# A change to a kernel

A Trainium2 kernel in raw Bass. Each change is traced through the code before it is run; then its result is given, and at the end why.

## The inputs

From the reference program:

~~~python
D_MODEL = 1024
BATCH = 1
SEQ = 512
DEPTH = 2
DEC_BATCH = 8
DEC_SEQ = 1
PAST_LEN = 1024
PAGE_SIZE = 128
N_MIXERS = 2
N_GLA_LAYERS = (DEPTH + 1) // 2
N_NSA_LAYERS = DEPTH // 2
D_FF = 4 * D_MODEL
EPS = 1e-6
GLA_HEADS = 4
GLA_DK_TOT = D_MODEL // 2
GLA_DV_TOT = D_MODEL
GLA_DK = GLA_DK_TOT // GLA_HEADS
GLA_DV = GLA_DV_TOT // GLA_HEADS
GLA_GATE_RANK = 16
GLA_TAU = 16.0
GLA_CHUNK = 64
GLA_IN = 2 * GLA_DK_TOT + 2 * GLA_DV_TOT + GLA_GATE_RANK
NSA_HEADS = 16
NSA_KV_HEADS = 4
NSA_GROUP = NSA_HEADS // NSA_KV_HEADS
HEAD_DIM = D_MODEL // NSA_HEADS
NSA_QD = NSA_HEADS * HEAD_DIM
NSA_KVD = NSA_KV_HEADS * HEAD_DIM
NSA_IN = NSA_QD + 6 * NSA_KVD + 3 * NSA_HEADS
L_CMP = 32
CMP_STRIDE = 16
CMP_HIDDEN = 4 * HEAD_DIM
L_SLC = 64
SLC_RATIO = L_SLC // CMP_STRIDE
N_SEL = 16
WINDOW = 512
NSA_QBLOCK = 64
ROT_DIM = HEAD_DIM // 4
ROPE_THETA = 500000.0
kernel_name = 'gla_nsa_hybrid_step'
~~~

The reference program's inputs, by name, type and shape:

~~~text
x_prompt: float32 [1, 512, 1024]
x_sample: float32 [8, 1, 1024]
state_gla: float32 [1, 8, 4, 128, 256]
cache_k_cmp: float32 [1, 80, 128, 4, 64]
cache_v_cmp: float32 [1, 80, 128, 4, 64]
cache_k_slc: float32 [1, 80, 128, 4, 64]
cache_v_slc: float32 [1, 80, 128, 4, 64]
cache_k_win: float32 [1, 8, 512, 4, 64]
cache_v_win: float32 [1, 8, 512, 4, 64]
page_table: int32 [8, 8]
norm_mix: float32 [2, 1024]
norm_mlp: float32 [2, 1024]
mlp_up: float32 [2, 1024, 4096]
mlp_down: float32 [2, 4096, 1024]
gla_w_in: float32 [1, 1024, 3088]
gla_w_gate2: float32 [1, 16, 512]
gla_b_gate: float32 [1, 512]
gla_g_out: float32 [1, 256]
gla_w_out: float32 [1, 1024, 1024]
nsa_w_in: float32 [1, 1024, 2608]
nsa_b_gate: float32 [1, 48]
nsa_g_q: float32 [1, 64]
nsa_g_k: float32 [1, 3, 64]
nsa_g_kcmp: float32 [1, 64]
nsa_cmp_pe: float32 [1, 2, 32, 64]
nsa_cmp_w1: float32 [1, 2, 32, 64, 256]
nsa_cmp_b1: float32 [1, 2, 256]
nsa_cmp_w2: float32 [1, 2, 256, 64]
nsa_w_out: float32 [1, 1024, 1024]
~~~

## The kernel

This version passes the check below. Parts that the changes do not touch are left out, as marked.

~~~python
import numpy as np
import concourse.bass as bass
from concourse import mybir
from contextlib import ExitStack
F32 = mybir.dt.float32
F32R = mybir.dt.float32r
BF16 = mybir.dt.bfloat16
I32 = mybir.dt.int32
ALU = mybir.AluOpType
ACT = mybir.ActivationFunctionType
AX = mybir.AxisListType
D = 1024
NP = 512
NS = 8
# ... lines 15 to 19 left out
TT = NP // 128
# ... lines 21 to 27 left out
HD = 64
KV, GQ = 4, 4
# ... lines 30 to 32 left out
CS = 16
# ... lines 34 to 38 left out
HH = PAST // CS
# ... lines 40 to 42 left out
PST = 5
# ... lines 44 to 48 left out
PANELS = 4
BLOCKS = 2 * DC
# ... lines 51 to 69 left out
def trunk(nc, ins, outs):
    ctx = ExitStack()
    with ctx:
# ... lines 73 to 174 left out
        kvt = carve("kvt", 5 * 12 * 128).rearrange("p (t n) -> p t n", t=5)
# ... lines 176 to 198 left out
        rows16 = [cols("hT", 0, 4096), W(0, 4096)]
# ... lines 200 to 202 left out
        xt_raw = [cols("lq", 768 * b, 768) for b in range(2)]
        ws_raw = [cols("lq", 1536 + 256 * b, 256) for b in range(2)]
        xt_high = [part(f"xt_high{b}", at["kvt"][0] + 1536 * 2 * b, 768) for b in range(3)]
        xt_rest = [part(f"xt_rest{b}", start, 768)
                   for b, start in enumerate((at["kvt"][0] + 1536, at["kvt"][0] + 1536 * 3, wk + 4352))]
        xt_part = [xt_high, xt_rest]
        st2 = W(10 * T, 1024).rearrange("p (s n) -> p s n", s=2)
        hid = W(10 * T + 1024, 1024).rearrange("p (c m n) -> p c m n", c=2, n=HH)
# ... lines 211 to 260 left out
        full = [sem(f"full{s}") for s in range(4)] + [sem("full_out_bank"), sem("full_cmp_bank")]
# ... lines 262 to 319 left out
        nsa_small_in = sem("nsa_small_in")
# ... lines 321 to 330 left out
        kv_out = sem("kv_out")
        cmp_out = sem("cmp_out")
# ... lines 333 to 335 left out
        rows_in = [sem(f"rows_in{p}") for p in range(2)]
        st_copied = sem("st_copied")
        xt_odd_high_ready, xt_dif_rest_ready = sem("xt_odd_high_ready"), sem("xt_dif_rest_ready")
# ... lines 339 to 357 left out
        full_mm = sem("full_mm")
# ... lines 359 to 379 left out
        def product(name, s):
            assert name not in turn
            turn[name] = (s, count[s])
            count[s] += 1
# ... lines 384 to 409 left out
        for what, n in GLA_STEPS:
# ... lines 411 to 418 left out
        chunks = [("kv", j) for j in KV_FIRST] + [("q", c) for c in range(DC)] + [("kv", j) for j in KV_LAST]
        kv_turned = {j: n + 1 for n, j in enumerate(KV_FIRST + KV_LAST)}
        is_roped = [kind == "q" or j in ROPED for kind, j in chunks]
        turned = [sum(is_roped[:n]) for n in range(len(chunks) + 1)]
        def steps():
            for n in range(len(chunks) + 3):
                if n < len(chunks):
                    yield "z", n
                if 0 <= n - 2 < len(chunks) and is_roped[n - 2]:
                    yield "sw", n - 2
                if 0 <= n - 1 < len(chunks) and is_roped[n - 1]:
                    yield "nm", n - 1
                if n >= len(chunks) and n < len(chunks) + 2:
                    yield ("gt", "gates")[n - len(chunks)], 0
                if 0 <= n - 3 < len(chunks) and chunks[n - 3][0] == "kv":
                    yield "tok", n - 3
# ... lines 435 to 471 stand in the diff
                n_act += 1
                copied[r, sp] = n_act
# ... lines 474 to 479 stand in the diff
                split_into[r, sp] = (n_act, n_dve)
            elif what == "g" and r % 5 < 4:
                n_hid += 2
            elif what == "ge":
                n_hid += 1
                hid_count[r] = n_hid
        def middle_bank(r):
            return slot[2 + r % 2][:, 1, :]
        def tokens_of(r):
            return (512, 768) if r % 5 < 4 else (128, 128)
        for what, r, sp in compression_steps():
# ... lines 491 to 497 stand in the diff
                product((what, r), 3)
        UNITS = DC * 2 * TT
        GROUPS = UNITS // 8
        def attention_steps():
            yield "prep", 0
            yield "rest", 0
            yield "cs", 0
            yield "cw", 0
            for u in range(UNITS + LAG + 1):
                j = u // 8 + 1
                if u < UNITS:
                    yield "s", u
                if u % 8 == 1 and j < GROUPS:
                    yield "prep", j
# ... lines 512 to 526 left out
        for what, n in attention_steps():
# ... lines 528 to 551 left out
        def where(name, i=None, n=0):
            if i is None:
                return turn[name]
            slots, base, per = turn[name]
            s = n % len(slots)
            return slots[s], i * per + (base[s] + n // len(slots))
        def claim(eng, name, i=None, n=0):
            s, k = where(name, i, n)
            if not isinstance(k, int) or k > 0:
                eng.wait_ge(free[s], k)
            return slot[s], full[s]
        def await_product(eng, name, i=None, n=0):
            s, k = where(name, i, n)
            eng.wait_ge(full[s], k + 1)
# ... lines 566 to 576 left out
        KV_OUT, CMP_OUT = 16 * 6, 16 * 6
# ... lines 578 to 597 left out
        def _(sp):
# ... lines 599 to 637 left out
            def rows_out(i):
                sp.wait_ge(kvt_ready, kv_turned[2 * i + 1])
                for o, src in ((4 + 2 * i, kvt[:, 0:TT, 256 * i:256 * i + 256]),
                               (5 + 2 * i, kvt[0:NS, TT, 256 * i:256 * i + 256])):
                    if o % 2 == 0:
                        dst = outs[o].rearrange("l o (t p) k d -> p (l o t) (k d)", p=128)
                    else:
                        dst = outs[o].rearrange("l b o k d -> (l b) (o k d)")
                    sp.dma_start(dst, src).then_inc(cmp_out if i < 3 else kv_out, 16)
            load_tiles(TILE_FF0, 16)
            for t in range(TILE_NSA_IN, TILE_NSA_OUT):
                load_tile(t, t % 2)
                if t == TILE_NSA_IN + 1:
                    sp.wait_ge(x_ready, X_FF0)
                    sp.dma_start(wgate.rearrange("p c n -> p (c n)"), ins["wgate"]).then_inc(nsa_small_in, 16)
                    sp.dma_start(w2.rearrange("p k c n -> p (k c n)"), ins["w2"]).then_inc(nsa_small_in, 16)
                    sp.dma_start(pages, ins["pages"]).then_inc(nsa_small_in, 16)
# ... lines 655 to 660 stand in the diff
                    sp.wait_ge(tile_used[1], (TILE_NSA_OUT - 1) // 2)
                else:
                    sp.wait_ge(w1_sum_rest_ready, 24)
                    sp.wait_ge(pe_sum_ready, 1)
                sp.dma_start(w1.rearrange("p j n -> p (j n)"), ins["w1"][kv, :, :]).then_inc(w1_in, 16)
# ... lines 666 to 677 stand in the diff
                sp.wait_ge(full[n % 2], where(("s", n))[1] + 1)
            for g in range(2):
                win_load("k_win", g, win_keys[g], win_in[2])
            sp.wait_ge(no_ready, GROUPS)
# ... lines 682 to 696 left out
        def _(pool):
# ... lines 698 to 715 left out
            def gla_weights_rest(n):
# ... lines 717 to 719 left out
                nc.gpsimd.tensor_tensor(gw_rest2[:, t % 2, :, columns], ring[:, t % 2, :, columns], high.bitcast(F32),
                                        ALU.subtract).then_inc(gw_rest_ready, 1)
# ... lines 722 to 731 left out
            def out_weights_rest(n):
                s, columns = (TILE_GLA_OUT + n // 4) % 2, slice(128 * (n % 4), 128 * (n % 4) + 128)
                pool.wait_ge(ow_high_ready, n + 1)
                nc.gpsimd.tensor_tensor(gw_rest2[:, s, :, columns], ring[:, s, :, columns],
                                        go_high_w[n % 4][:, :, :].bitcast(F32), ALU.subtract).then_inc(ow_rest_ready, 1)
# ... lines 737 to 741 left out
            for what, n in GLA_STEPS:
                if what == "db":
                    decay_keys(n)
                elif what == "st":
                    pool.wait_ge(st_ready, n + 1)
                    pool.dma_start(outs[2].rearrange("l b h k v -> (l b h) k v")[n, :, :],
                                   sT[:, n % 2, TT - 1, :]).then_inc(gs_out[n % 2], 16)
                elif what == "nr":
# ... lines 750 to 757 left out
            for n in range(1, DC):
                out_weights_rest(n)
            def gather(dst, cache, g, s):
                pool.indirect_dma_start(out=dst, out_offset=None, in_=ins[cache],
# ... lines 762 to 772 stand in the diff
                    nc.gpsimd.tensor_tensor(pw_part[0][1][:, :, 0:48], wgate, pw_part[0][0][:, :, 0:48].bitcast(F32),
                                            ALU.subtract).then_inc(pw_rest_ready, 1)
                    return
                t = TILE_NSA_IN + n // 4
                high, rest = projection_parts(n)
                nc.gpsimd.tensor_tensor(rest[:, :, :], ring[:, t % 2, :, 128 * (n % 4):128 * (n % 4) + 128],
                                        high[:, :, :].bitcast(F32), ALU.subtract).then_inc(pw_rest_ready, 1)
# ... lines 780 to 785 left out
            for c in range(DC // 2):
                pool.wait_ge(mixed_high_ready, DC + c + 1)
                nc.gpsimd.tensor_tensor(u_part[1][:, c, :], hT[:, c, :], u_part[0][:, c, :].bitcast(F32),
                                        ALU.subtract).then_inc(mixed_rest_ready[0], 1)
            for what, n in steps():
                if what == "z" and n + 2 <= len(chunks):
                    projection_rest(n + 2)
                    if n == 6:
# ... lines 794 to 796 left out
                        rows_load(0)
                elif what == "sw":
                    pool.wait_ge(full[where(("sw", n))[0]], where(("sw", n))[1] + 1)
# ... lines 800 to 828 stand in the diff
                for a in range(2):
                    rows = pst[:, n % PST, a, 0:w]
                    last = nc.gpsimd.tensor_scalar(rows, rows, small[:, 8 * (n % 4) + 6 + a:8 * (n % 4) + 7 + a], None, ALU.mult)
                last.then_inc(p_ready, 1)
            pool.wait_ge(full_mm, 80)
            for what, n in attention_steps():
                if what == "prep":
# ... lines 836 to 838 left out
                    if n == GROUPS - 2:
                        gather(slc_rows[0], "k_slc", 0, slc_in[0])
                    elif n == GROUPS - 1:
                        pool.wait_ge(w1_in, 48)
                        gather(slc_rows[1], "k_slc", 1, slc_in[1])
# ... lines 844 to 847 left out
            pool.wait_ge(full[1], where(("s", UNITS - 1))[1] + 1)
            pool.wait_ge(full[0], where(("s", UNITS - 2))[1] + 1)
# ... lines 850 to 856 left out
            nc.gpsimd.memset(cols("nq", 0, (CS + RT + 2) * 128), 0.0).then_inc(prob_zero, 1)
# ... lines 858 to 860 left out
            for n in range(DC):
                s, columns = (TILE_NSA_OUT + n // 4) % 2, slice(128 * (n % 4), 128 * (n % 4) + 128)
                pool.wait_ge(ow_high_ready, DC + n + 1)
                nc.gpsimd.tensor_tensor(gw_rest2[:, s, :, columns], ring[:, s, :, columns],
                                        no_high_w[n % 4][:, :, :].bitcast(F32), ALU.subtract).then_inc(ow_rest_ready, 1)
            pool.wait_ge(y_ready, 2 * DC)
            pool.dma_start(outs[0].rearrange("o (t p) n -> p (o t) n", p=128), yout).then_inc(y_out, 16)
            pool.dma_start(outs[1].rearrange("b o n -> b (o n)"), youts).then_inc(y_out, 16)
# ... lines 869 to 871 left out
            pool.wait_ge(kv_out, KV_OUT)
# ... lines 873 to 875 left out
        def _(act):
# ... lines 877 to 904 left out
            for c in range(DC):
# ... lines 906 to 910 left out
                if c == 4:
                    act.wait_ge(gla_small_in, 48)
                    nc.scalar.activation(wgr_part[0][:, :, :], wgr, ACT.Copy).then_inc(wgr_high_ready, 1)
# ... lines 914 to 918 left out
            for n in range(GH):
                act.wait_ge(full[where(("gq", n))[0]], where(("gq", n))[1] + 1)
# ... lines 921 to 927 left out
            for n in range(GH):
                act.wait_ge(full[where(("gk", n))[0]], where(("gk", n))[1] + 1)
# ... lines 930 to 944 left out
            for n in range(20):
# ... lines 946 to 949 left out
                rows = 128 if t < TT else NS
# ... lines 951 to 1056 left out
            def projection_high(n):
# ... lines 1058 to 1066 left out
                nc.scalar.activation(projection_parts(n)[0][:, :, :], ring[:, t % 2, :, 128 * (n % 4):128 * (n % 4) + 128],
                                     ACT.Copy).then_inc(pw_high_ready, 1)
            def nsa_out_weights_high(n):
                nc.scalar.activation(no_high_w[n % 4][:, :, :], ring[:, (TILE_NSA_OUT + n // 4) % 2, :,
                                                                    128 * (n % 4):128 * (n % 4) + 128],
                                     ACT.Copy).then_inc(ow_high_ready, 1)
            def feed_forward(layer, x_before):
                base = TILE_FF1 if layer else TILE_FF0
                def weights_high(i, k):
# ... lines 1076 to 1078 left out
                    nc.scalar.activation(w_part[k % 4][0][:, :, :], ring[:, s, :, 128 * (k % 4):128 * (k % 4) + 128],
                                         ACT.Copy).then_inc(w_high_ready, 1)
# ... lines 1081 to 1083 left out
                else:
                    act.wait_ge(kv_out, KV_OUT)
                for c in range(DC):
# ... lines 1087 to 1096 left out
                    nc.scalar.activation(h_part[0][:, c, :], gx2[:, c % 2, :], ACT.Copy).then_inc(h_high_ready, 1)
# ... lines 1098 to 1100 left out
                def panel(i, last):
                    for n in range(BLOCKS):
                        ps, fr = await_product(act, ("ff", layer), i, n)
                        done = i * DC + (PANELS * DC * layer + n + 1)
                        if n < DC:
# ... lines 1106 to 1108 left out
                            act.wait_ge(relu_ready, done)
# ... lines 1110 to 1114 left out
                        if n < DC:
                            act.wait_ge(usq_ready, done)
# ... lines 1117 to 1125 left out
            for c in range(DC):
                act.wait_ge(h_ready, DC + c + 1)
                nc.scalar.activation(u_part[0][:, c, :], hT[:, c, :], ACT.Copy).then_inc(mixed_high_ready, 1)
# ... lines 1129 to 1137 left out
            for n, (kind, j) in enumerate(chunks):
# ... lines 1139 to 1143 left out
                nc.scalar.activation(halves(z4[:, n % 4, :]), tok(ps), ACT.Copy).then_inc(z_ready, 1)
# ... lines 1145 to 1153 left out
            nc.scalar.activation(halves(z4[0:48, 0, :]), tok(ps)[0:48, :, :], ACT.Copy).then_inc(z_ready, 1)
# ... lines 1155 to 1159 left out
            for what, r, sp in compression_steps():
                kv, g = r // 5, r % 5
                rows_turned = (8 if g < 4 else 2) * HH
                if what == "x":
                    if g == 0:
                        if sp == 0:
                            act.wait_ge(w1_in, 16 * (kv + 2))
# ... lines 1167 to 1186 stand in the diff
                        act.wait_ge(xt_odd_high_ready, copied[r, sp])
                    act.sem_inc(free[where(("xt2", r, sp))[0]], 1)
# ... lines 1189 to 1195 stand in the diff
                        act.wait_ge(full[3], where(("c", r - 1))[1] + 1)
                    middle = middle_bank(r).rearrange("p (c j) -> p c j", c=2)
                    nc.scalar.activation(hid.rearrange("p c m n -> p c (m n)").rearrange("p c (j x) -> p c j x", x=2),
                                         middle.unsqueeze(3).to_broadcast([128, 2, 256, 2]), ACT.Copy).then_inc(hid_ready, 1)
                elif what == "ge":
                    ps, fr = await_product(act, ("hid", r))
                    act.wait_ge(bias_ready, kv + 1)
                    if g < 4:
                        act.wait_ge(hid_ready, hid_count[r] - 1)
                        act.sem_inc(fr, 1)
                    else:
                        act.wait_ge(full[3], where(("c", r - 1))[1] + 1)
                    for c in range(2):
                        h2 = hid[:, c, :, :].rearrange("p m n -> p (m n)")[:, 0:rows_turned]
# ... lines 1210 to 1212 left out
                    if g == 4:
                        act.wait_ge(hid_ready, hid_count[r])
# ... lines 1215 to 1224 left out
                elif what == "cn":
                    ps, fr = await_product(act, ("cn", r))
# ... lines 1227 to 1243 left out
            for what, n in exps_behind():
                if what == "prep":
                    p, t = n // 4, n % 4
                    q = slice(128 * t, 128 * t + 128)
                    if n == 0:
                        act.wait_ge(full_mm, 80)
# ... lines 1250 to 1252 left out
                    for e in range(2):
                        for half in (e, 1 - e):
                            nc.scalar.activation(ks_high[e][64 * half:64 * half + 64, p, :, q],
                                                 nk[64 * e:64 * e + 64, p::2, q], ACT.Copy).then_inc(ks_high_ready, 1)
# ... lines 1257 to 1259 left out
                elif what == "s":
# ... lines 1261 to 1265 left out
                    if n >= PST:
                        act.wait_ge(full[2], where(("t", n - PST))[1] + 1)
# ... lines 1268 to 1274 left out
                elif what == "t":
                    t = unit(n)[1]
                    ps, fr = await_product(act, ("t", n))
                    if n == 0:
                        act.wait_ge(kv_out, KV_OUT)
                        act.wait_ge(cmp_out, CMP_OUT)
                    if n >= 4:
                        act.wait_ge(pv_done, n // 2 - 1)
                    nc.scalar.activation(ptt[n % 4][:, 0:t + 1, :, :].rearrange("p k a q -> p a k q"),
                                         ps[:, :, 0:128 * (t + 1)].rearrange("p a (k q) -> p a k q", q=128),
                                         ACT.Copy).then_inc(pt_ready, 1)
                    act.wait_ge(pt_ready, n + 1)
                    act.sem_inc(fr, 1)
                elif what == "ct":
# ... lines 1289 to 1291 left out
                    nc.scalar.activation(pct[:, n % 2, :, :], ps[:, 0, 0:256].rearrange("p (e q) -> p e q", e=2),
                                         ACT.Copy).then_inc(pct_ready, 1)
# ... lines 1294 to 1342 left out
        def _(dve):
# ... lines 1344 to 1555 left out
            def weights_rest(layer, i, k):
                base = TILE_FF1 if layer else TILE_FF0
                s = (base + k // 4) % 2
                done = i * BLOCKS + (PANELS * BLOCKS * layer + k + 1)
# ... lines 1560 to 1562 left out
                if k % 4 == 3:
                    dve.wait_ge(w_rest_ready, done)
                    dve.sem_inc(tile_used[s], 1)
            def feed_forward(layer, before):
# ... lines 1567 to 1570 left out
                def panel(i, last):
                    for n in range(BLOCKS):
                        ps, fr = await_product(dve, ("ff", layer), i, n)
                        if n < DC:
                            u = usq2[:, n % 2, :]
                            done = i * DC + (PANELS * DC * layer + n + 1)
                            dve.wait_ge(relu_ready, done)
# ... lines 1578 to 1587 left out
                        if n < DC:
                            dve.wait_ge(u_high_ready, done)
                            nc.vector.tensor_tensor(u_part[1][:, n, :], u, u_part[0][:, n, :].bitcast(F32),
                                                    ALU.subtract).then_inc(u_rest_ready, 1)
# ... lines 1592 to 1599 left out
            for c in range(DC // 2, DC):
                dve.wait_ge(mixed_high_ready, DC + c + 1)
                nc.vector.tensor_tensor(u_part[1][:, c, :], hT[:, c, :], u_part[0][:, c, :].bitcast(F32),
                                        ALU.subtract).then_inc(mixed_rest_ready[1], 1)
# ... lines 1604 to 1606 left out
            dve.wait_ge(nsa_small_in, 48)
# ... lines 1608 to 1620 left out
            for what, n in steps():
# ... lines 1622 to 1636 left out
                elif what == "tok":
                    ps, fr = await_product(dve, ("tok", n))
                    nc.vector.tensor_copy(kvt[:, 0:TT, 128 * j:128 * j + 128], ps[:, 0, :].rearrange("p (t n) -> p t n", t=TT))
                    nc.vector.tensor_copy(kvt[0:NS, TT, 128 * j:128 * j + 128], ps[0:NS, 1, 0:128]).then_inc(kvt_ready, 1)
# ... lines 1641 to 1649 left out
            for x in xt_raw:
                link(nc.vector.tensor_copy(x[:, 766:768], cols("zerosb", 0, 2)))
            dve.wait_ge(cmp_out, CMP_OUT)
            link(nc.vector.memset(kcz, 0.0))
            for what, r, sp in compression_steps():
                kv, g = r // 5, r % 5
# ... lines 1656 to 1660 left out
                    dve.wait_ge(bias_ready, r + 1)
                    dve.sem_inc(fr, 1)
                elif what == "x":
                    if g == 0:
# ... lines 1665 to 1672 stand in the diff
                            if j == 0:
                                if of:
                                    dve.wait_ge(bias_ready, 1)
                                ins_ = nc.vector.tensor_scalar(pe_sum, w1[:, j, :], column, None, ALU.mult)
                            else:
                                ins_ = nc.vector.scalar_tensor_tensor(pe_sum, w1[:, j, :], column, pe_sum, ALU.mult, ALU.add)
                            link(ins_)
                        if sp == (6 if r == 1 else 7):
                            dve.sem_inc(pe_sum_ready, 1)
# ... lines 1682 to 1690 stand in the diff
                        nc.vector.tensor_tensor(w1_part[1][:, sp::8, :], w1[:, sp::8, :],
                                                w1_part[0][:, sp::8, :].bitcast(F32), ALU.subtract).then_inc(w1_sum_rest_ready, 1)
                        dve.wait_ge(w1_high_ready, 16 * kv + 2 * sp + 2)
# ... lines 1694 to 1711 stand in the diff
                elif what == "cn":
                    w = 252 if g < 4 else 2 * NBP
                    reciprocal_root(kcr[:, 0:w])
                    for p in range(2):
# ... lines 1716 to 1725 left out
                elif what == "c" and kv == 1:
# ... lines 1727 to 1744 left out
            for what, n in attention_steps():
                if what == "prep":
                    p, t, x = n // 4, n % 4, n % 2
                    q = slice(128 * t, 128 * t + 128)
                    if n == 0:
                        dve.wait_ge(full_mm, 80)
                    elif n >= 2:
                        dve.wait_ge(full[1], where(("s", 8 * n - 9))[1] + 1)
                        dve.wait_ge(full[0], where(("s", 8 * n - 10))[1] + 1)
# ... lines 1754 to 1757 left out
                    for e in range(2):
                        own, other = slice(64 * e, 64 * e + 64), slice(64 - 64 * e, 128 - 64 * e)
                        nc.vector.tensor_tensor(qs[other, x, e, :, :], nq[own, 4 * p:4 * p + 4, q],
                                                qs[own, x, e, :, :].bitcast(F32), ALU.subtract).then_inc(qk_ready, 1)
                elif what == "rest":
# ... lines 1763 to 1765 left out
                    for e in range(2):
                        own = slice(64 * e, 64 * e + 64)
                        nc.vector.tensor_tensor(ks_rest[e][own, p, :, q], nk[own, p::2, q],
                                                ks_high[e][own, p, :, q].bitcast(F32), ALU.subtract).then_inc(qk_ready, 1)
                elif what == "cs":
# ... lines 1771 to 1776 left out
                    if n:
                        dve.wait_ge(full[CMP_BANK], where(("ct", n - 1))[1] + 1)
                    nc.vector.tensor_tensor(pcs, sc, spread(cw[0]), ALU.subtract).then_inc(c_diff, 1)
# ... lines 1780 to 1913 left out
        def _(pe):
# ... lines 1915 to 1977 left out
            for n in range(20):
# ... lines 1979 to 1981 left out
                rows = 128 if t < TT else NS
# ... lines 1983 to 2105 left out
            for what, n in steps():
# ... lines 2107 to 2126 left out
                elif what == "gates":
                    pe.wait_ge(z_ready, len(chunks) + 1)
                    ps, fu = claim(pe, ("gates", 0))
                    for t in range(5):
                        rows = 128 if t < TT else NS
                        last = nc.tensor.transpose(ps[0:rows, 0, 48 * t:48 * t + 48], z4[0:48, 0, 128 * t:128 * t + rows],
                                                   ident[0:48, 0:48])
                    last.then_inc(fu, 1)
                else:
                    if is_roped[n]:
                        pe.wait_ge(roped, turned[n] + 1)
                    pe.wait_ge(z_ready, n + 1)
                    src = nk[:, {4: 0, 5: 1, 8: 2, 9: 3}[j], :] if j in (4, 5, 8, 9) else z4[:, n % 4, :]
                    ps, fu = claim(pe, ("tok", n))
# ... lines 2141 to 2146 stand in the diff
                hr = nr // seqs
                w = seqs * nb
                if what == "pb":
                    pe.wait_ge(pe_sum_ready, r + 1)
                    ps, fu = claim(pe, ("pb", r))
                    for c in range(2):
                        last = mm(ps[:, 0, c:c + 1], pe_sum[:, 128 * c:128 * c + 128], C("tri")[:, 127:128],
# ... lines 2154 to 2174 stand in the diff
                            last = mm(psh[:, 0, 0:256], xt_part[xp][b][:, half:half + 128],
                                      w1_part[wp][:, 8 * half + sp, :], start=sp == 0 and half == 0 and wp == xp,
                                      stop=sp == 7 and half == 1 and wp == 1)
                    elif what == "ma":
                        for c in range(2):
                            for half in range(2):
                                for wp, xp in terms:
                                    last = mm(psh[:, c, 256 * half:256 * half + 256],
# ... lines 2183 to 2186 left out
                    else:
                        for c in range(2):
                            for wp, xp in terms:
                                last = mm(middle_bank(r)[:, 256 * c:256 * c + 256], ws_part[wp][:, sp, 128 * c:128 * c + 128],
                                          xt_part[xp][b][:, 0:256], start=sp == 0 and c == 0 and wp == xp,
# ... lines 2192 to 2199 stand in the diff
                    pe.wait_ge(hid_rows_ready, kv + 1)
                    for c in range(2):
                        last = nc.tensor.transpose(slot[s][:, 1, 128 * c:128 * c + 128], hid_rows[:, 128 * c:128 * c + 128], ident)
                    last.then_inc(full[s], 1)
                elif what == "c":
                    hid_of = lambda c: hid[:, c, :, :].rearrange("p m n -> p (m n)")[:, 0:KV * nr]\
                        .rearrange("p (m n) -> p m n", n=hr)
                    pe.wait_ge(hid_ready, hid_count[r])
                    ps, fu = claim(pe, ("c", r))
                    if kv == 0:
                        for h in range(KV):
# ... lines 2211 to 2303 left out
            def turn_keys(m):
# ... lines 2305 to 2313 left out
                src = (win_keys[g] if half == 2 else slc_rows[g]).rearrange("q (s x) -> q s x", x=256)
# ... lines 2315 to 2446 left out
def kernel(**inputs):
# ... lines 2448 to 2472 left out
    rows16 = lambda c: c[0].reshape(-1, CS * KV * HD)
# ... lines 2474 to 2499 left out
    outs = [nc.dram_tensor(f"out_{i:02d}", s, F32, kind="ExternalOutput").ap() for i, s in enumerate(shapes)]
# ... lines 2501 to 2503 left out
~~~

## The check

Each version is built for the chip and then run in the instruction-level simulator with its race detector on. The run must end, and the outputs must be finite and agree with the reference within bounds. A version can fail by a data race, a semaphore race, a deadlock, NaN or inf, wrong values, a read of memory that it has not written, or a refusal by the build. The simulator fills memory that was never written with NaN and refuses most reads of bytes that still belong to an earlier tile.

## Change 1, to the kernel above

~~~diff
--- before.py
+++ after.py
@@ -435,37 +435,52 @@
         product(("ms", 2), 2)
         for what, n in steps():
             product((what, n), {"z": n % 2, "nm": 2, "sw": 3, "tok": 3, "gt": 0, "gates": 1}[what])
+        def group_places(full, prompt):
+            for sp in range(3):
+                yield full, sp
+            for sp in range(5):
+                yield prompt, sp
+                yield full, 3 + sp
+            for sp in range(5, 8):
+                yield prompt, sp
+        PLACES = [(r, sp) for r in range(3) for sp in range(8)] + list(group_places(3, 4)) + \
+                 [(r, sp) for r in range(5, 8) for sp in range(8)] + list(group_places(8, 9))
+        place = {at_: i for i, at_ in enumerate(PLACES)}
+        CACHED = [0, 1, 2, 3, 5, 6, 7, 8]
         def compression_steps():
             def tail(what, r):
                 if what != "cn" or r < 5:
                     yield what, r, 0
-            tails = {10: [(0, "g")], 16: [(0, "ge")], 18: [(0, "c"), (1, "g")], 20: [(0, "cn")],
-                     19: [(1, "ge")], 22: [(1, "c")], 24: [(1, "cn")]}
-            for done in range(2, 9):
-                for sp, what in ((2, "g"), (3, "ge"), (4, "c"), (6, "cn")):
-                    tails[8 * done + 8 + sp] = [(done, what)]
-            for i in range(80):
-                r, sp = i // 8, i % 8
+            tails = {10: [(0, "g")], 16: [(0, "ge")], 18: [(0, "c"), (1, "g")], 19: [(1, "ge")], 20: [(0, "cn")],
+                     22: [(1, "c")], 24: [(1, "cn")], 26: [(2, "g")], 27: [(2, "ge")], 28: [(2, "c")], 30: [(2, "cn")],
+                     40: [(3, "g")], 41: [(3, "ge")], 42: [(3, "c"), (4, "hc")], 44: [(3, "cn"), (4, "ht")],
+                     45: [(4, "ge")], 46: [(4, "c")], 48: [(4, "cn")], 50: [(5, "g")], 51: [(5, "ge")], 52: [(5, "c")],
+                     58: [(6, "g")], 59: [(6, "ge")], 60: [(6, "c")], 66: [(7, "g")], 67: [(7, "ge")], 68: [(7, "c")],
+                     79: [(8, "g")]}
+            for i, (r, sp) in enumerate(PLACES):
                 yield "x", r, sp
+                if i + 1 < len(PLACES) and PLACES[i + 1][0] % 5 == 4:
+                    yield "st", *PLACES[i + 1]
                 if i:
-                    yield "xs", (i - 1) // 8, (i - 1) % 8
+                    yield "xs", *PLACES[i - 1]
                 if i >= 2:
-                    yield "ma", (i - 2) // 8, (i - 2) % 8
-                if (r, sp) in ((1, 7), (6, 1)):
+                    yield "ma", *PLACES[i - 2]
+                if i in (15, 49):
                     yield "pb", r // 5, 0
-                if r == 5 and sp == 2:
-                    yield "ht", 4, 0
                 for done, what in tails.get(i, ()):
                     yield from tail(what, done)
                 if i >= 2:
-                    yield "mb", (i - 2) // 8, (i - 2) % 8
+                    yield "mb", *PLACES[i - 2]
             yield "xs", 9, 7
-            for sp in (6, 7):
-                yield "ma", 9, sp
-                yield "mb", 9, sp
-            for what in ("ht", "ge", "c"):
+            yield "ma", 9, 6
+            yield "mb", 9, 6
+            yield "ge", 8, 0
+            yield "ma", 9, 7
+            yield "c", 8, 0
+            yield "mb", 9, 7
+            for what in ("hc", "ht", "ge", "c"):
                 yield what, 9, 0
-        copied, split_from, split_into, hid_count = {}, {}, {}, {}
+        copied, split_from, split_into, hid_count, st_count = {}, {}, {}, {}, {}
         n_act = n_dve = n_hid = 0
         for what, r, sp in compression_steps():
             if what == "x":
@@ -474,6 +489,9 @@
                 if r % 5 < 4:
                     n_dve += 1
                     split_from[r, sp] = n_dve
+            elif what == "st":
+                n_act += 1
+                st_count[r, sp] = n_act
             elif what == "xs":
                 n_act += 1
                 n_dve += 1
@@ -491,7 +509,7 @@
             if what == "pb":
                 product(("pb", r), 2)
             elif what == "x":
-                product(("xt2", r, sp), 2 + sp % 2)
+                product(("xt2", r, sp), 2 + place[r, sp] % 2)
             elif what == "ma" and sp == 0:
                 product(("hid", r), r % 2)
             elif what in ("c", "cn"):
@@ -655,6 +673,10 @@
                     sp.dma_start(x_rows, xT.rearrange("p c t -> p (c t)")).then_inc(w1_in, 16)
                 for i in {TILE_NSA_OUT - 2: (0, 1, 2), TILE_NSA_OUT - 1: (4,)}.get(t, ()):
                     rows_out(i)
+            def prompt_rows(kv):
+                src = outs[4 + 2 * kv].rearrange("l o (n q t) k d -> q (l o n) t (k d)", q=4, t=4)
+                for q in range(4):
+                    sp.dma_start(kvt[32 * q:32 * q + 32, 0:4, 1024:1280], src[q, :, :, :]).then_inc(nsa_small_in, 16)
             assert (TILE_NSA_OUT - 1) % 2 == 0
             for kv in range(2):
                 if kv == 0:
@@ -666,12 +688,17 @@
                 if kv == 0:
                     rows_out(3)
                     rows_out(5)
+                    sp.wait_ge(kv_out, KV_OUT)
+                    sp.wait_ge(cmp_out, CMP_OUT)
+                    prompt_rows(0)
             sp.wait_ge(gates_ready, 1)
             for o in range(2):
                 sp.dma_start(gate_rows[o, :, :, :].rearrange("p g x -> g p x"),
                              gates[o:NS:2, TT, :].rearrange("b (p x) -> b p x", p=2)).then_inc(gates_saved, 16)
             sp.wait_ge(gates_saved, 32)
             sp.dma_start(gs, gate_rows[:, :, :, :].rearrange("o p g (h j) -> (o p g h) j", j=3)).then_inc(gs_in, 16)
+            sp.wait_ge(xt_odd_high_ready, st_count[4, 7])
+            prompt_rows(1)
             def win_load(cache, g, rows, s):
                 sp.dma_start(rows, ins[cache][2 * g:2 * g + 2, :].rearrange("b (n f) -> (b n) f", n=HH)).then_inc(s, 16)
             for n in (UNITS - 1, UNITS - 2):
@@ -762,11 +789,8 @@
                                         in_offset=bass.IndirectOffsetOnAxis(ap=rows_of[:, g:g + 1], axis=0)).then_inc(s, 16)
             def rows_load(r):
                 kv, g = r // 5, r % 5
-                if g < 4:
-                    gather(rows16[r % 2], "k_cmp" if kv == 0 else "v_cmp", g, rows_in[r % 2])
-                else:
-                    src = outs[4 + 2 * kv].rearrange("l o (n s) k d -> (l o n) (s k d)", s=CS)
-                    pool.dma_start(rows16[r % 2][0:NP // CS, :], src).then_inc(rows_in[r % 2], 16)
+                k = CACHED.index(r)
+                gather(rows16[k % 2], "k_cmp" if kv == 0 else "v_cmp", g, rows_in[k % 2])
             def projection_rest(n):
                 pool.wait_ge(pw_high_ready, n + 1)
                 if n == len(chunks):
@@ -800,29 +824,26 @@
                     nc.gpsimd.tensor_tensor(z4[:, n % 4, :], z4[:, n % 4, :], C("cos"), ALU.mult).then_inc(cos_ready, 1)
                 elif what == "gt":
                     pool.wait_ge(full[where(("gt", 0))[0]], where(("gt", 0))[1] + 1)
-            for r in range(10):
-                nr = 128 if r % 5 < 4 else NP // CS
-                pool.wait_ge(rows_in[r % 2], 16 * (r // 2 + 1))
-                rows = rows16[r % 2][0:nr, :].rearrange("p (s k d) -> p k s d", s=CS, k=KV)
+            for k, r in enumerate(CACHED):
+                pool.wait_ge(rows_in[k % 2], 16 * (k // 2 + 1))
+                rows = rows16[k % 2].rearrange("p (s k d) -> p k s d", s=CS, k=KV)
                 for sp in range(8):
-                    if r or sp > 1:
-                        r0, sp0 = (r, sp - 2) if sp > 1 else (r - 1, sp + 6)
-                        pool.wait_ge(full[2 + sp % 2], where(("xt2", r0, sp0))[1] + 1)
+                    i = place[r, sp]
+                    if i >= 2:
+                        pool.wait_ge(full[2 + i % 2], where(("xt2", *PLACES[i - 2]))[1] + 1)
                     if (r, sp) == (0, 2):
                         pool.wait_ge(roped, turned[len(chunks)])
                         pool.wait_ge(full[where(("gates", 0))[0]], where(("gates", 0))[1] + 1)
                         rows_load(1)
-                    nc.gpsimd.tensor_copy(st2[0:nr, sp % 2, :].rearrange("p (k s d) -> p k s d", k=KV, s=2),
+                    nc.gpsimd.tensor_copy(st2[:, i % 2, :].rearrange("p (k s d) -> p k s d", k=KV, s=2),
                                           rows[:, :, 2 * sp:2 * sp + 2, :]).then_inc(st_copied, 1)
                 if r == 7:
                     pool.wait_ge(kc_ready, 5)
                     pool.wait_ge(bias_ready, 2)
                     nc.gpsimd.memset(vcz, 0.0).then_inc(vcz_lq_zero, 1)
-                if r + 2 < 10:
-                    pool.wait_ge(st_copied, 8 * r + 8)
-                    if r + 2 == 4:
-                        pool.wait_ge(cmp_out, CMP_OUT)
-                    rows_load(r + 2)
+                if k + 2 < len(CACHED):
+                    pool.wait_ge(st_copied, 8 * k + 8)
+                    rows_load(CACHED[k + 2])
             def scale_rows(n):
                 w = 128 * (unit(n)[1] + 1)
                 pool.wait_ge(weight_ready, n + 1)
@@ -1167,20 +1188,27 @@
                             if kv == 0:
                                 act.wait_ge(full[0], where(("gt", 0))[1] + 1)
                         if kv:
-                            act.wait_ge(full_mm, 8 * (r - 1) + sp + 1)
+                            act.wait_ge(full_mm, place[4, sp] + 1)
                         nc.scalar.activation(w1_part[0][:, sp::8, :], w1[:, sp::8, :], ACT.Copy).then_inc(w1_high_ready, 1)
                     ps, fr = await_product(act, ("xt2", r, sp))
-                    if 8 * r + sp >= 2:
-                        i = 8 * r + sp - 2
-                        act.wait_ge(xt_dif_rest_ready, split_into[i // 8, i % 8][1])
+                    i = place[r, sp]
+                    if i >= 2:
+                        act.wait_ge(xt_dif_rest_ready, split_into[PLACES[i - 2]][1])
                     odd = ps[:, 0, 1:512:2] if g < 4 else ps[:, 0, 0:128]
-                    nc.scalar.activation(xt_raw[sp % 2][:, 0:256 if g < 4 else 128], odd, ACT.Copy)\
+                    nc.scalar.activation(xt_raw[i % 2][:, 0:256 if g < 4 else 128], odd, ACT.Copy)\
                         .then_inc(xt_odd_high_ready, 1)
                     if g == 0:
                         act.wait_ge(w1_sum_rest_ready, 24 * kv + 3 * sp + 1)
                         nc.scalar.activation(ws_part[0][:, sp, :], ws_raw[sp % 2], ACT.Copy).then_inc(w1_high_ready, 1)
+                elif what == "st":
+                    i, q = place[r, sp], 32 * (sp // 2)
+                    act.wait_ge(nsa_small_in, 48 + 64 * (kv + 1))
+                    act.wait_ge(full[2 + i % 2], where(("xt2", *PLACES[i - 2]))[1] + 1)
+                    rows = kvt[q:q + 32, 2 * (sp % 2):2 * (sp % 2) + 2, 1024:1280]
+                    nc.scalar.activation(st2[0:32, i % 2, :].rearrange("p (k s d) -> p k s d", k=KV, s=2),
+                                         rows.rearrange("p s (k d) -> p k s d", k=KV), ACT.Copy).then_inc(xt_odd_high_ready, 1)
                 elif what == "xs":
-                    i = 8 * r + sp
+                    i = place[r, sp]
                     if g < 4:
                         act.wait_ge(xt_dif_rest_ready, split_from[r, sp])
                     else:
@@ -1189,7 +1217,7 @@
                     if i >= 3:
                         act.wait_ge(full_mm, i - 2)
                     w = tokens_of(r)[1]
-                    nc.scalar.activation(xt_high[i % 3][:, 0:w], xt_raw[sp % 2][:, 0:w], ACT.Copy).then_inc(xt_odd_high_ready, 1)
+                    nc.scalar.activation(xt_high[i % 3][:, 0:w], xt_raw[i % 2][:, 0:w], ACT.Copy).then_inc(xt_odd_high_ready, 1)
                 elif what == "g" and g < 4:
                     await_product(act, ("hid", r))
                     if r:
@@ -1665,8 +1693,8 @@
                         dve.wait_ge(w1_in, 16 * (kv + 2))
                         nc.vector.tensor_tensor(ws_raw[sp % 2], w1[:, sp, :], w1[:, sp + 8, :], ALU.add)\
                             .then_inc(w1_sum_rest_ready, 1)
-                    if r in (1, 4) and (r, sp) != (1, 7):
-                        of = r // 4
+                    if r in (1, 3) and (r, sp) != (1, 7):
+                        of = r // 3
                         dve.wait_ge(w1_in, 16 * (of + 2))
                         for j in (range(16 * sp // 7, 16 * (sp + 1) // 7) if r == 1 else (2 * sp, 2 * sp + 1)):
                             column = P("cmp_pe")[:, 16 * of + j:16 * of + j + 1]
@@ -1682,9 +1710,9 @@
                     if g < 4:
                         ps = slot[where(("xt2", r, sp))[0]]
                         dve.wait_ge(xt_odd_high_ready, copied[r, sp])
-                        odd = xt_raw[sp % 2][:, 0:256]
-                        nc.vector.tensor_tensor(xt_raw[sp % 2][:, 256:512], ps[:, 0, 0:512:2], odd, ALU.subtract)
-                        nc.vector.tensor_tensor(xt_raw[sp % 2][:, 512:767], ps[:, 0, 2:512:2], odd[:, 0:255], ALU.subtract)\
+                        raw = xt_raw[place[r, sp] % 2]
+                        nc.vector.tensor_tensor(raw[:, 256:512], ps[:, 0, 0:512:2], raw[:, 0:256], ALU.subtract)
+                        nc.vector.tensor_tensor(raw[:, 512:767], ps[:, 0, 2:512:2], raw[:, 0:255], ALU.subtract)\
                             .then_inc(xt_dif_rest_ready, 1)
                     if g == 0:
                         dve.wait_ge(w1_high_ready, 16 * kv + 2 * sp + 1)
@@ -1694,18 +1722,18 @@
                         nc.vector.tensor_tensor(ws_part[1][:, sp, :], ws_raw[sp % 2],
                                                 ws_part[0][:, sp, :].bitcast(F32), ALU.subtract).then_inc(w1_sum_rest_ready, 1)
                 elif what == "xs":
-                    i, w = 8 * r + sp, tokens_of(r)[1]
+                    i, w = place[r, sp], tokens_of(r)[1]
                     dve.wait_ge(xt_odd_high_ready, split_into[r, sp][0])
-                    nc.vector.tensor_tensor(xt_rest[i % 3][:, 0:w], xt_raw[sp % 2][:, 0:w],
+                    nc.vector.tensor_tensor(xt_rest[i % 3][:, 0:w], xt_raw[i % 2][:, 0:w],
                                             xt_high[i % 3][:, 0:w].bitcast(F32), ALU.subtract).then_inc(xt_dif_rest_ready, 1)
                 elif what == "g" and g < 4:
                     dve.wait_ge(hid_ready, hid_count[r] - 2)
                     sums = hid.rearrange("p c m n -> p c (m n)").rearrange("p c (j x) -> p c j x", x=2)
                     ends = slot[where(("hid", r))[0]].rearrange("p c (x j) -> p c j x", x=2)
                     nc.vector.tensor_tensor(sums, ends, sums, ALU.add).then_inc(hid_ready, 1)
-                elif what == "ht":
+                elif what == "hc":
                     hidden = slot[where(("hid", r))[0]]
-                    dve.wait_ge(full_mm, 8 * r + 8)
+                    dve.wait_ge(full_mm, place[r, 7] + 1)
                     if r == 9:
                         dve.wait_ge(full[0], where(("hid", 4))[1] + 1)
                     nc.vector.tensor_copy(hid_rows, hidden[:, 0, 0:256]).then_inc(hid_rows_ready, 1)
@@ -2141,6 +2169,7 @@
                     for t in range(TT):
                         nc.tensor.transpose(ps[:, 0, 128 * t:128 * t + 128], src[:, 128 * t:128 * t + 128], ident)
                     nc.tensor.transpose(ps[0:NS, 1, 0:128], src[:, NP:T], ident).then_inc(fu, 1)
+            hidden_of = {}
             for what, r, sp in compression_steps():
                 kv, g = r // 5, r % 5
                 nr, nb, seqs = (128, NB, 2) if g < 4 else (NP // CS, NBP, 1)
@@ -2154,21 +2183,26 @@
                                   start=True, stop=True)
                     last.then_inc(fu, 1)
                 elif what == "x":
-                    pe.wait_ge(st_copied, 8 * r + sp + 1)
+                    if g < 4:
+                        pe.wait_ge(st_copied, 8 * CACHED.index(r) + sp + 1)
+                    else:
+                        pe.wait_ge(xt_odd_high_ready, st_count[r, sp])
                     ps, fu = claim(pe, ("xt2", r, sp))
                     for h in range(KV):
-                        last = nc.tensor.transpose(ps[:, 0, nr * h:nr * h + nr], st2[0:nr, sp % 2, 128 * h:128 * h + 128],
+                        last = nc.tensor.transpose(ps[:, 0, nr * h:nr * h + nr],
+                                                   st2[0:nr, place[r, sp] % 2, 128 * h:128 * h + 128],
                                                    ident[0:nr, 0:nr])
                     last.then_inc(fu, 1)
                 elif what in ("ma", "mb"):
-                    b = (8 * r + sp) % 3
+                    b = place[r, sp] % 3
                     terms = ((0, 0), (0, 1), (1, 0))
                     if what == "ma":
                         if sp == 0:
-                            psh, fuh = claim(pe, ("hid", r))
+                            hidden_of[r] = claim(pe, ("hid", r))
                         pe.wait_ge(xt_dif_rest_ready, split_into[r, sp][1])
                         if g == 0:
                             pe.wait_ge(w1_sum_rest_ready, 24 * kv + 3 * sp + 3)
+                    psh = hidden_of[r][0]
                     if g == 4:
                         half = int(what == "mb")
                         for wp, xp in terms:
@@ -2192,8 +2226,9 @@
                                           stop=sp == 7 and wp == 1, skip_group_check=True)
                     if what == "mb":
                         last.then_inc(full_mm, 1)
+                    fuh = hidden_of[r][1]
                     if what == "mb" and sp == 7 and g < 4:
-                        pe.wait_ge(full_mm, 8 * r + 8)
+                        pe.wait_ge(full_mm, place[r, 7] + 1)
                         pe.sem_inc(fuh, 1)
                 elif what == "ht":
                     s, k = where(("hid", r))
~~~

### Trace

1. Hunks in order.
 - `PLACES`/`place`/`CACHED`: interleaves group 3 with 4 and 8 with 9. New steps are "st" and "hc".
 - Counting: "st" adds to `n_act` and fills `st_count`. `xt2` moves to slot `2 + place % 2`.
 - SP: `prompt_rows(kv)` reads `outs[4 + 2*kv]` into `kvt[..., 1024:1280]` and increments `nsa_small_in`.
 - Pool: `rows_load` is gathers only, the copy loop runs over `CACHED`, and the `cmp_out` wait is removed.
 - ACT: parity by place, a new "st" copy from kvt to `st2`, and the `full_mm` wait becomes `place[4, sp] + 1`.
 - DVE: `pe_sum` for kv 1 moves from r=4 to r=3, parity by place, "ht" becomes "hc".
 - PE: x waits on either of two semaphores, buffers go by place, `hidden_of` is kept per r.

2. Places by hand.
 - 0..23 are r 0..2. Then 24 (3,0), 25 (3,1), 26 (3,2), 27 (4,0), 28 (3,3), 29 (4,1), 30 (3,4), 31 (4,2), 32 (3,5), 33 (4,3), 34 (3,6), 35 (4,4), 36 (3,7), 37 (4,5), 38 (4,6), 39 (4,7).
 - 40..63 are r 5..7. 64..79 repeat the pattern, with (8,7)=76, (9,6)=78, (9,7)=79. In all 80 entries, each once.
 - The loop yields "mb" for places 0..77 and the tail yields 78 and 79, so the `full_mm` total stays 80.

3. Do the prompt tokens land where "st" looks?
 - Source `(n q t)` with q=4, t=4 gives token 16n+4q+t, n=32. The destination is partition 32q+n, tile t, shape [32, 4, 256] on both sides.
 - "st" with sp reads partitions `32*(sp//2)` and tiles `2*(sp%2)` onward, which are tokens 16n+2sp and 16n+2sp+1. For sp=7: q=3, t=2,3, tokens 14 and 15.
 - The rearranged shapes are [32,4,2,64] on both sides. Partition starts are 0/32/64/96 and the DMA partitions stay in dim 0. Values agree.

4. Are the DRAM rows written, and is the kvt range free?
 - `rows_out(0..2)` give 6*16=96 on `cmp_out`; `rows_out(3..5)` give 96 on `kv_out`. SP waits for both totals before `prompt_rows(0)`, so outs[4], outs[6] and the outgoing read of kvt 1024:1280 by `rows_out(4)` have landed.
 - Within kvt, `xt_high` starts at 0, 3072 and 6144, and `xt_rest` at 1536 and 4608, each 768 long. In each 1536-wide tile they end at column 768, so 1024:1280 is disjoint.
 - Other carvings over kvt are in left-out lines and are not judged.
 - `prompt_rows(1)` waits `xt_odd_high_ready >= st_count[4,7]`, ACT's last kv 0 copy. That closes the overwrite.

5. Can `nsa_small_in` be met by the wrong increments?
 - Totals are 48, then 112, then 176. The printed DVE wait for 48 precedes its "tok" copies, whose `kvt_ready` gates `rows_out(5)` and hence `kv_out`. So 48 was reached before the first prompt DMA is issued.
 - ACT waits 112 for kv 0. `prompt_rows(1)` comes after those copies, so 112 and 176 each need every DMA so far. The Trainium skill's DMA page warns that partial counts of two DMAs on one semaphore can mislead; each wait here is for the full total, so that warning does not apply.

6. `st2` ownership.
 - ACT "st" for place i waits on the product of place i-2. For i=27 that is (3,1), place 25. Pool wrote place 25, PE read it, then ACT writes.
 - Pool at (3,3), i=28, waits place 26. At (5,0), i=40, it waits 38 = (4,6), ACT's buffer 0. At (5,1) it waits 39.
 - PE for a prompt place waits `st_count`; for a cached one `8*CACHED.index(r)+sp+1`, so (5,0) waits 33, matching Pool's 33rd copy. Transposes read only `0:nr`, 32 rows for a prompt. Closed.

7. Does "st" make a cycle?
 - st(i) follows x(i-1) on ACT and waits for `nsa_small_in` and PE x(i-2). PE x(i) waits st(i).
 - ACT x(i-1) waits PE x(i-1) and DVE's split of place i-3, yielded at step i-2. At i=39: st sits in step 38 and waits x(37). The first prompt of kv 1, i=67, needs 176, gated by place 39. SP's intervening w1 load waits for 24 and `pe_sum_ready` 1, both reached by r=1. No cycle.

8. Slots 2 and 3.
 - Slot 3 carries odd places plus c and cn. All loop steps with c or cn (18, 20, 22, 24, 28, 30, 42, 44, 46, 48, 52, 60, 68) are even, after "xs" of the odd place has freed the slot. c(8) comes after xs(9,7).
 - pb on slot 2 is at 15 and 49, both odd. Good.

9. Hidden banks while two groups are open.
 - hid(3) is slot 1, hid(4) slot 0, middle(3) slot 3 bank 1. The PSUM page's danger, one group's first matmul clearing another's bits, needs a shared bank; the open groups share none.
 - hid(4) is claimed at step 29, and its predecessor hid(2) is released by ge(2) at 27. hid(5) is claimed at 42 after ge(3) at 41. hid(6) is claimed at 50 after ge(4) at 45.
 - hid(8) is claimed at 66 after ge(6) at 59; hid(9) at 69 after ge(7) at 67. Middle(5) overwrites middle(3) after that hid(5) claim, and ge(3) waits for g(3).
 - The kernel would have mixed `psh` between groups with a single name; `hidden_of[r]` separates them. `("hid",3)` completes at `place[3,7]+1`=37.

10. The tail steps.
 - g(3) at 40 follows mb(3,7) at 38; g(8) at 79 follows mb place 76 at 78. hc(4) at 42 waits `full_mm` 40, reached by mb(4,7) at 41. ht(4) at 44 writes bank 1, ge(4) at 45 waits c(3) from 42, and g(5) at 50 waits c(4) from 46.
 - At the end ge(8), c(8) precede ge(9), and c(8) lies between ma and mb of (9,7) in a different slot. hc(9) waits 80.

11. Weights.
 - x(5,sp) rewrites `w1_part` and `ws_part` after `place[4,sp]+1`: 28 for sp 0, 40 for sp 7. (3,sp) always precedes (4,sp), so both readers are done. mb(4,7) is at 41, x(5,7) at 47.
 - `pe_sum` for r=3: `of = 3//3` = 1, r=1 gives 0. It waits `w1_in` 48 and `bias_ready` 1 (pb at 15). `pe_sum_ready` 2 is given at (3,7), before pb(1) at 49.

12. The xt buffers.
 - ACT "xs" waits `full_mm >= i-2`, which frees buffer i%3. Raw buffers wait `split_into[PLACES[i-2]]`. Counting order, x then st then xs, equals ACT's emission order.
 - A prompt reads column 128 with `half=1`. It holds finite data from an earlier 768-wide place and lands in the unused last row.

13. Pool rows: k=0..7 wait 16,16,32,32,...,64,64 and reload after `8*k+8`. The removed `cmp_out` wait guarded only the DRAM read that Pool no longer makes; SP has it now. Left-out waits on `rows_in` or `st_copied` are not judged.

14. Nothing printed fails. The riskiest new access is the DMA into `kvt[..., 1024:1280]` beside live xt buffers, closed in the printed code by the 768-column extents and by SP's waits on `kv_out`, `cmp_out` and `st_count[4,7]`. The remaining doubt is an unseen carving over that range. The forecast is a pass.

Verdict before the run: it passes the check (chance of passing: 82 in 100).

### Result

The version passed the check. It also gave the right result on a Trainium2 chip.

## Why change 1 passed

A near version deadlocked:

~~~text
DeadlockException: Deadlock detected!
simulate(): machine quiescent with 29 timeline(s) still parked — deadlock:
  core 0 I-13181: parked on SemWait { wait: SyncWait { sync_type: semaphore, id: 108, ant_name: Some("free2"), wait_mode: sem_ge_imm, wait_value: Some(76), wait_reg: None }, receive_overhead_ns: 29 }
  core 0 I-2217: parked on SemWait { wait: SyncWait { sync_type: semaphore, id: 101, ant_name: Some("full1"), wait_mode: sem_ge_imm, wait_value: Some(57), wait_reg: None }, receive_overhead_ns: 4 }
[cut]
~~~

From that version to this one:

~~~diff
--- before.py
+++ after.py
@@ -2170,4 +2170,5 @@
                         nc.tensor.transpose(ps[:, 0, 128 * t:128 * t + 128], src[:, 128 * t:128 * t + 128], ident)
                     nc.tensor.transpose(ps[0:NS, 1, 0:128], src[:, NP:T], ident).then_inc(fu, 1)
+            hidden_of = {}
             for what, r, sp in compression_steps():
                 kv, g = r // 5, r % 5
@@ -2198,8 +2199,9 @@
                     if what == "ma":
                         if sp == 0:
-                            psh, fuh = claim(pe, ("hid", r))
+                            hidden_of[r] = claim(pe, ("hid", r))
                         pe.wait_ge(xt_dif_rest_ready, split_into[r, sp][1])
                         if g == 0:
                             pe.wait_ge(w1_sum_rest_ready, 24 * kv + 3 * sp + 3)
+                    psh = hidden_of[r][0]
                     if g == 4:
                         half = int(what == "mb")
@@ -2225,4 +2227,5 @@
                     if what == "mb":
                         last.then_inc(full_mm, 1)
+                    fuh = hidden_of[r][1]
                     if what == "mb" and sp == 7 and g < 4:
                         pe.wait_ge(full_mm, place[r, 7] + 1)
~~~

Interleaving keeps two hidden groups open. `ma` (3,0) is place 24 and claims `("hid", 3)`, slot 1, in step 26; `ma` (4,0) is place 27 and claims `("hid", 4)`, slot 0, in step 29. Group 3's last `mb`, place 36, comes in step 38. `hidden_of[r] = claim(pe, ("hid", r))`, read back through `hidden_of[r][0]` and `hidden_of[r][1]`, keeps each group's bank and semaphore.

The near version has one pair, `psh, fuh = claim(pe, ("hid", r))`. After step 29 both names mean slot 0, so group 3's remaining hidden matmuls that use `psh` go into group 4's bank, and its closing `pe.sem_inc(fuh, 1)` raises full0 instead of full1. `await_product(act, ("hid", r))` for r = 3 in step 40 then has no increment to meet. The message shows I-2217 parked on full1 at 57, likely this wait. A parked ACT cannot free slot 2 in later "xs" steps, so I-13181, likely PE's claim of a later even place, parks on free2 at 76. The message names neither engine. The rule comes from the code: a product's completion must be raised on the semaphore that `where` gives its waiter. The matmuls in the wrong bank would also spoil values, masked by the deadlock (not run).

The trace in hindsight. The forecast was right. Step 9 decided it: it saw both groups open and stated that "`hidden_of[r]` separates them", which is exactly what the near version lacks. It spoke only of mixed `psh`; the parked wait follows from mixed `fuh`. Step 14 ranked the DMA into `kvt[..., 1024:1280]` as riskiest instead.

The recount gives the same places (36, 39, 76, 79), `full_mm` thresholds (28, 37, 40, 80) and semaphore totals (96, 112, 176).

Step 4 left other carvings over kvt open and step 13 the unseen Pool waits; the pass settles both for the simulator, and the reported chip run gave the right result. Step 12's "unused last row" rests on left-out consumers.

To carry over. When a change interleaves accumulation groups that used to run one after another, list every Python name set at a group's first step and read at its last, and check that the bank and the completion semaphore are looked up by group at each use.
